# A change to a kernel

A Trainium2 kernel in Tile. Each change is traced through the code before it is run; then its result is given, and at the end why.

## The reference

~~~python
import numpy as np
def setup_inputs():
    batch, heads, seq, dim = 8, 12, 512, 64
    return {
        "Q": np.random.randn(batch, heads, seq, dim).astype(np.float32),
        "K": np.random.randn(batch, heads, seq, dim).astype(np.float32),
        "V": np.random.randn(batch, heads, seq, dim).astype(np.float32),
    }
def reference(Q: np.ndarray, K: np.ndarray, V: np.ndarray) -> np.ndarray:
    Q_feat = np.maximum(0, Q)
    K_feat = np.maximum(0, K)
    KV = np.einsum('bhkd,bhkv->bhdv', K_feat, V)
    K_sum = np.sum(K_feat, axis=2)
    numerator = np.einsum('bhqd,bhdv->bhqv', Q_feat, KV)
    denominator = np.einsum('bhqd,bhd->bhq', Q_feat, K_sum)
    return (numerator / (denominator[:, :, :, None] + 1e-10)).astype(np.float32)
import numpy as _np_drawn
_drawn = setup_inputs
def setup_inputs():
    _np_drawn.random.seed(103631162)
    return _drawn()
~~~

## The kernel

This version passes the check below.

~~~python
from concourse import mybir
import concourse.bass as bass
import concourse.tile as tile
def kernel_body(
    tc: tile.TileContext,
    Q: bass.AP,
    K: bass.AP,
    V: bass.AP,
    out: bass.AP,
):
    nc = tc.nc
    B, H, S, D = Q.shape
    assert D == 64
    P = 128
    D1, D4 = D + 1, D + 4
    R = S * 4 // P
    RQ = 2 * R
    U = RQ // 2
    NO = B * H // 8
    assert NO * 8 == B * H and R == 16
    RING = 6
    NOUT = 11
    RUNS = (1,) * 11
    HEAD = 5
    fp32 = mybir.dt.float32
    bf16 = mybir.dt.bfloat16
    Act = mybir.ActivationFunctionType
    Alu = mybir.AluOpType
    PE, PL, VE, AC, SP = nc.tensor, nc.gpsimd, nc.vector, nc.scalar, nc.sync
    def view(X):
        return X.rearrange("b h s d -> (b h s d)").rearrange("(n p f) -> n p f", p=P, f=RQ * D)
    Qr, Kr, Vr, Or = view(Q), view(K), view(V), view(out)
    def sb(name, shape, dt):
        return nc.alloc_sbuf_tensor(name, shape, dt)[:]
    handles = []
    def sems(*names):
        new = [nc.alloc_semaphore(n) for n in names]
        handles.extend(new)
        return new
    ident = sb("ident", [P, P], bf16)
    ident32 = sb("ident32", [P, P], fp32)
    mask_k = sb("mask_k", [P, 2], fp32)
    mask_v = sb("mask_v", [P, 2], fp32)
    mask_h = sb("mask_h", [P, 8, 2], fp32)
    k_all = sb("k_all", [P, RING, RQ, D], bf16)
    v_all = sb("v_all", [P, RING, RQ, D], bf16)
    q_all = sb("q_all", [P, RING + 1, U * P], bf16)
    o_sb = [sb(f"o_sb{i}", [P, RQ, D], fp32) for i in range(NOUT)]
    k8, v8 = o_sb[0], o_sb[1]
    q_sb = sb("q_sb", [P, U, P], bf16)
    qt_sb = sb("qt_sb", [P, U, P], bf16)
    kf = [sb(f"kf{i}", [P, R, 2, D], bf16) for i in range(2)]
    vo_all = sb("vo", [P, 2, R, 2, D4], bf16)
    vo = [vo_all[:, i] for i in range(2)]
    kvd = sb("kvd", [P, 8, 2 * D1], bf16)
    ot = sb("ot", [P, U, 8, 16], fp32)
    own = sb("own", [P, U, 8, 2], fp32)
    den = sb("den", [P, RQ], fp32)
    rec = [sb(f"rec{i}", [P, RQ], fp32) for i in range(2)]
    ps_kv = nc.alloc_psum_tensor("ps_kv", [P, 2, 512], fp32)[:]
    ps_q = [nc.alloc_psum_tensor(f"ps_q{i}", [P, 512], fp32)[:] for i in range(2)]
    ps_o = [nc.alloc_psum_tensor(f"ps_o{i}", [P, 1024], fp32)[:] for i in range(2)]
    ps_den = ps_q[1][:, 0:256].rearrange("p (u h c) -> p u h c", u=U, h=8)
    ID, STG, PR0, PR1, DEN, NRM0, NRM1, DV = sems(
        "id", "stg", "pr0", "pr1", "den", "nrm0", "nrm1", "dv")
    VC, KVD, OT = sems("vc", "kvd", "ot")
    CQ0, CQ1, CK0, CK1, CB0, CB1, CD, CO0, CO1 = sems(
        "cq0", "cq1", "ck0", "ck1", "cb0", "cb1", "cd", "co0", "co1")
    landed = {}
    ALL, LAST = sems("all", "last")
    stored = [sems(f"st{o}")[0] if o + NOUT < NO else ALL if o < NO - 2 else LAST for o in range(NO)]
    def land(name):
        landed[name], = sems(name)
        return landed[name]
    PE.addr_align(256, offset=0, max_nops=0)
    for eng, to, X, c in ((SP, k8, Kr, "k0"), (AC, v8, Vr, "v0")):
        d = eng.dma_start(out=to.rearrange("p r d -> p (r d)"), in_=X[0]).then_inc(land(c), 16)
        tc.no_tile_sem_insts.add(d.ins.name)
    tc.close()
    tc.compile()
    PL.addr_align(128, offset=112, max_nops=0)
    VE.addr_align(128, offset=120, max_nops=0)
    PL.dma_start(out=q_all[:, RING], in_=Qr[0], single_packet=True).then_inc(land("q0"), 16)
    run_of = {0: 0}
    def slot(o):
        return (o - 1) % RING if o > 0 else RING
    def load(o, n):
        last, to = o + n - 1 - RING, slot(o)
        for X, tile_, c, freed in ((Kr, k_all, "k", PR1), (Vr, v_all, "v", VC), (Qr, q_all, "q", None)):
            if last > 0 and freed:
                PL.wait_ge(freed, last + 1)
            t = tile_ if c == "q" else tile_.rearrange("p n r d -> p n (r d)")
            PL.dma_start(out=t[:, to:to + n], in_=X[o:o + n].rearrange("n p f -> p n f"),
                         single_packet=True).then_inc(land(f"{c}{o}"), 16)
        for i in range(o, o + n):
            run_of[i] = o
    def store(eng, o):
        eng.wait_ge(NRM1, o + 2)
        kw = {"single_packet": True} if eng is PL else {}
        eng.dma_start(out=Or[o], in_=o_sb[(o + 2) % NOUT].rearrange("p r d -> p (r d)"), **kw).then_inc(stored[o], 16)
    PL.memset(ident, 0.0).then_inc(ID, 1)
    PL.wait_ge(ID, 1)
    PL.affine_select(out=ident, in_=ident, compare_op=Alu.not_equal, fill=1.0, base=0,
                     pattern=[[-1, P]], channel_multiplier=1).then_inc(ID, 1)
    o, done = 1, 0
    for n in RUNS:
        while done < o + n - 1 - RING - HEAD + 1:
            store(PL, done)
            done += 1
        load(o, n)
        o += n
    assert o == NO
    for i in range(done, NO - 2):
        store(PL, i)
    for i in range(NO - 2, NO):
        store(SP, i)
    seen = set()
    def arrived(eng, c, o):
        s = landed[f"{c}{run_of[o]}"]
        if (eng.engine, s.num) not in seen:
            seen.add((eng.engine, s.num))
            eng.wait_ge(s, 16)
    def back(j):
        for v in range(8):
            t = PE.transpose(ps_o[j][:, P * v:P * v + P], ot[:, 8 * j + v].rearrange("p h c -> p (h c)"), ident32)
        t.then_inc((CB0, CB1)[j], 1)
    def into(i):
        PE.wait_ge(STG, i)
        for j in range(2):
            if j:
                PE.wait_ge(DEN, i)
            dst = ps_q[j].bitcast(bf16).rearrange("p (u f) -> p u f", u=U // 2)
            for u in range(U // 2):
                if j and u == U // 2 - 1:
                    PE.wait_ge(VC, i)
                t = PE.transpose(dst[:, u], q_sb[:, j * (U // 2) + u], ident)
            t.then_inc((CQ0, CQ1)[j], 1)
        for g in range(2):
            PE.wait_ge((PR0, PR1)[g], i)
            for r in range(R):
                for half in range(2):
                    rows = slice(64 * half, 64 * half + 64)
                    t = PE.matmul(ps_kv[:, half, 0:2 * (D + 2)].rearrange("p (t d) -> p t d", t=2),
                                  kf[g][rows, r].rearrange("p s d -> p (s d)"), vo[g][rows, r, :, 1:D4 - 1],
                                  start=(g == 0 and r == 0), stop=(g == 1 and r == R - 1), skip_group_check=True)
            t.then_inc((CK0, CK1)[g], 1)
    def turn(i):
        with PE.If(i < NO + 1):
            into(i)
        PE.wait_ge(OT, i)
        back(0)
        back(1)
        PE.wait_ge(KVD, i)
        for u in range(U):
            t = PE.matmul(ps_den[:, u], qt_sb[:, u], kvd[:, :, 0:2 * D1:2 * D1 - 1],
                          start=True, stop=True, skip_group_check=True)
        t.then_inc(CD, 1)
        q = qt_sb.rearrange("p u (h c) -> p u h c", h=8)
        for j in range(2):
            PE.wait_ge((NRM0, NRM1)[j], i)
            ps = ps_o[j].rearrange("p (h u c) -> p h u c", h=4, u=U)
            for h in range(4):
                t = PE.matmul(ps[:, h], kvd[:, 4 * j + h, 1:2 * D + 1], q[:, :, 4 * j + h, :],
                              start=True, stop=True, skip_group_check=True)
            t.then_inc((CO0, CO1)[j], 1)
    with PE.Fori(1, NO + 2) as i:
        turn(i)
    def v_rows(o, g):
        rows = slice(R * g, R * g + R)
        return v_all[:, slot(o), rows] if o > 0 else v8[:, rows]
    def k_rows(o, g):
        rows = slice(R * g, R * g + R)
        return k_all[:, slot(o), rows] if o > 0 else k8[:, rows]
    def v_scalar(o):
        arrived(AC, "v", o)
        if o == 0:
            AC.wait_ge(ID, 5)
        AC.activation(vo[0][:, :, 1, 2:D + 2], v_rows(o, 0), Act.Copy, scale=mask_v[:, 1:2]).then_inc(VC, 1)
    v_scalar(0)
    for o in range(NO):
        for j in range(2):
            AC.wait_ge((CQ0, CQ1)[j], o + 1)
            AC.activation(qt_sb[:, j * (U // 2):(j + 1) * (U // 2)],
                          ps_q[j].bitcast(bf16).rearrange("p (u f) -> p u f", u=U // 2), Act.Relu)
        AC.wait_ge(CK1, o + 1)
        for s in range(2):
            for c in range(2):
                t = AC.copy(
                    kvd[64 * c:64 * c + 64, s::2, c * D1:c * D1 + D1].rearrange("p (g t) d -> p g t d", t=2),
                    ps_kv[64 * s:64 * s + 64, :, 0:2 * (D + 2)].rearrange(
                        "p g (t d) -> p g t d", t=2)[:, :, :, c:c + D1])
        t.then_inc(KVD, 1)
        if o + 1 < NO:
            v_scalar(o + 1)
        for j in range(2):
            AC.wait_ge((CO0, CO1)[j], o + 1)
            t = AC.copy(ot[:, :, 4 * j:4 * j + 4],
                        ps_o[j].rearrange("p (h u c) -> p u h c", h=4, u=U))
        t.then_inc(OT, 1)
    AC.wait_ge(KVD, NO)
    AC.wait_ge(DEN, NO + 1)
    AC.sem_inc(KVD, 1)
    def prep(o, g):
        arrived(VE, "k", o)
        for s in range(2):
            VE.tensor_scalar(kf[g][:, :, s, :], k_rows(o, g), scalar1=0.0,
                             scalar2=mask_k[:, s:s + 1], op0=Alu.max, op1=Alu.mult)
        arrived(VE, "v", o)
        for t in range(1 + g):
            if t and o:
                VE.wait_ge(DV, 2 * o + DV0)
            x = VE.tensor_scalar(vo[g][:, :, t, 2:D + 2], v_rows(o, g), scalar1=mask_v[:, t:t + 1],
                                 scalar2=None, op0=Alu.mult)
        x.then_inc((PR0, PR1)[g], 1)
    def stage(o):
        arrived(VE, "q", o)
        VE.tensor_copy(q_sb.rearrange("p u f -> p (u f)"), q_all[:, slot(o)]).then_inc(STG, 1)
    def norm(o):
        dst = o_sb[(o + 2) % NOUT]
        if o >= NOUT:
            VE.wait_ge(stored[o - NOUT], 16)
        if o == NO - 1:
            VE.wait_ge(DV, 2 * o + 2 + DV0)
        if o == NOUT - 1:
            VE.wait_ge(VC, 1)
        for j in range(2):
            rs = slice(R * j, R * j + R)
            VE.wait_ge((CB0, CB1)[j], o + 2)
            VE.tensor_tensor(dst[:, rs], ps_o[j].rearrange("p (r d) -> p r d", d=D),
                             rec[o % 2][:, rs].unsqueeze(2).to_broadcast([P, R, D]),
                             op=Alu.mult).then_inc((NRM0, NRM1)[j], 1)
    def denominators(o):
        VE.wait_ge(CD, o + 1)
        VE.scalar_tensor_tensor(
            own.rearrange("p u h c -> p u (h c)"), ps_den.rearrange("p u h c -> p u (h c)"), 1e-10,
            mask_h.rearrange("p h c -> p (h c)").unsqueeze(1).to_broadcast([P, U, 16]),
            op0=Alu.add, op1=Alu.mult).then_inc(DEN, 1)
        VE.wait_ge(DEN, o + 2)
        VE.tensor_reduce(out=den.rearrange("p (u c) -> p u c", c=2), in_=own.rearrange("p u h c -> p u c h"),
                         op=Alu.add, axis=mybir.AxisListType.X).then_inc(DV, 1)
        VE.wait_ge(DV, 2 * o + 1 + DV0)
        VE.reciprocal(rec[o % 2], den).then_inc(DV, 1)
    VE.memset(kvd.rearrange("p h d -> p (h d)").bitcast(fp32), 0.0).then_inc(DEN, 1)
    VE.memset(ot.rearrange("p u h c -> p (u h c)"), 0.0).then_inc(OT, 1)
    VE.wait_ge(ID, 2)
    VE.tensor_copy(ident32, ident).then_inc(ID, 1)
    VE.wait_ge(ID, 3)
    VE.tensor_reduce(out=mask_v, in_=ident32.rearrange("p (a t b) -> p t a b", a=2, t=2),
                     op=Alu.add, axis=mybir.AxisListType.XY).then_inc(ID, 1)
    VE.tensor_reduce(out=mask_k, in_=ident32.rearrange("p (t s b) -> p s t b", t=4, s=2),
                     op=Alu.add, axis=mybir.AxisListType.XY).then_inc(NRM0, 1)
    VE.tensor_reduce(out=mask_h, in_=ident32.rearrange("p (h b) -> p h b", h=8).unsqueeze(2).to_broadcast([P, 8, 2, 16]),
                     op=Alu.add, axis=mybir.AxisListType.X).then_inc(NRM1, 1)
    VE.wait_ge(ID, 4)
    VE.tensor_copy(vo_all.rearrange("p g r t d -> p (g r) t d")[:, :, :, 1:D4 - 1][:, :, :, 0:D + 2:D1],
                   mask_v.unsqueeze(1).unsqueeze(3).to_broadcast([P, 2 * R, 2, 2])).then_inc(ID, 1)
    DV0 = 0
    VE.wait_ge(ID, 5)
    prep(0, 0)
    prep(0, 1)
    stage(0)
    for o in range(NO):
        if o + 1 < NO:
            VE.wait_ge(CK0, o + 1)
            prep(o + 1, 0)
            stage(o + 1)
        if o > 0:
            norm(o - 1)
        denominators(o)
        if o + 1 < NO:
            prep(o + 1, 1)
    norm(NO - 1)
    SP.wait_ge(CO1, NO + 1)
    SP.wait_ge(ALL, 16 * (NOUT - 2))
    SP.wait_ge(LAST, 32)
    used = sorted(s.num for s in handles)
    assert used == list(range(used[0], used[-1] + 1))
    SP.sem_clear(range(used[0], used[-1] + 1))
_INS = ['Q', 'K', 'V']
_OUTS = [((8, 12, 512, 64), 'float32')]
def kernel(**inputs):
    import numpy as _np
    import concourse.bacc as _bacc
    import concourse.tile as _tile
    from concourse import mybir as _mybir
    from concourse.bass_utils import run_bass_kernel_spmd as _run
    nc = _bacc.Bacc("TRN2", target_bir_lowering=False, num_devices=1)
    arrays, args = {}, []
    for name in _INS:
        a = _np.ascontiguousarray(inputs[name])
        if a.dtype.kind in "iu":
            a = a.astype(_np.int64)
        arrays[f"in_{name}_dram"] = a
        args.append(nc.dram_tensor(f"in_{name}_dram", a.shape, _mybir.dt.from_np(a.dtype), kind="ExternalInput").ap())
    for i, (shape, dtype) in enumerate(_OUTS):
        dt = _mybir.dt.from_np(_np.dtype(dtype))
        args.append(nc.dram_tensor(f"out_{i}_dram", shape, dt, kind="ExternalOutput").ap())
    with _tile.TileContext(nc) as tc:
        kernel_body(tc, *args)
    r = _run(nc, [arrays], core_ids=[0])
    got = tuple(r.results[0][f"out_{i}_dram"] for i in range(len(_OUTS)))
    return got[0]
~~~

## The check

Each version is built for the chip and then run in the instruction-level simulator with its race detector on. The run must end, and the outputs must be finite and agree with the reference within bounds. A version can fail by a data race, a semaphore race, a deadlock, NaN or inf, wrong values, a read of memory that it has not written, or a refusal by the build. The simulator fills memory that was never written with NaN and refuses most reads of bytes that still belong to an earlier tile. Tile gives a tile its slot at its first write; tiles of one tag take their slots in the order in which the code first writes them, while other ready work may be reordered; a deadlock over slots is found when the kernel is built.

## Change 1, to the kernel above

~~~diff
--- before.py
+++ after.py
@@ -61,13 +61,14 @@
     ps_q = [nc.alloc_psum_tensor(f"ps_q{i}", [P, 512], fp32)[:] for i in range(2)]
     ps_o = [nc.alloc_psum_tensor(f"ps_o{i}", [P, 1024], fp32)[:] for i in range(2)]
     ps_den = ps_q[1][:, 0:256].rearrange("p (u h c) -> p u h c", u=U, h=8)
+    ALL, LAST = sems("all", "last")
+    GONE, = sems("gone")
     ID, STG, PR0, PR1, DEN, NRM0, NRM1, DV = sems(
         "id", "stg", "pr0", "pr1", "den", "nrm0", "nrm1", "dv")
     VC, KVD, OT = sems("vc", "kvd", "ot")
     CQ0, CQ1, CK0, CK1, CB0, CB1, CD, CO0, CO1 = sems(
         "cq0", "cq1", "ck0", "ck1", "cb0", "cb1", "cd", "co0", "co1")
     landed = {}
-    ALL, LAST = sems("all", "last")
     stored = [sems(f"st{o}")[0] if o + NOUT < NO else ALL if o < NO - 2 else LAST for o in range(NO)]
     def land(name):
         landed[name], = sems(name)
@@ -112,6 +113,7 @@
     assert o == NO
     for i in range(done, NO - 2):
         store(PL, i)
+    PL.sem_inc(GONE, 1)
     for i in range(NO - 2, NO):
         store(SP, i)
     seen = set()
@@ -271,11 +273,13 @@
             prep(o + 1, 1)
     norm(NO - 1)
     SP.wait_ge(CO1, NO + 1)
+    SP.wait_ge(GONE, 1)
+    used = sorted(s.num for s in handles if s.num not in (ALL.num, LAST.num))
+    assert used == list(range(used[0], used[-1] + 1))
+    SP.sem_clear(range(used[0], used[-1] + 1))
     SP.wait_ge(ALL, 16 * (NOUT - 2))
     SP.wait_ge(LAST, 32)
-    used = sorted(s.num for s in handles)
-    assert used == list(range(used[0], used[-1] + 1))
-    SP.sem_clear(range(used[0], used[-1] + 1))
+    SP.sem_clear(range(ALL.num, LAST.num + 1))
 _INS = ['Q', 'K', 'V']
 _OUTS = [((8, 12, 512, 64), 'float32')]
 def kernel(**inputs):
~~~

### Trace

1. The diff, hunk by hunk.
- Hunk 1: `ALL, LAST` are allocated first, then a new semaphore `GONE`, then the rest. Semaphore numbers shift; no buffer or bank changes.
- Hunk 2: `PL.sem_inc(GONE, 1)` follows the last `store(PL, i)`.
- Hunk 3: SP gains `wait_ge(GONE, 1)`. The clear is split: all but `ALL`, `LAST` are cleared before the waits on `ALL` and `LAST`; those two are cleared after.

2. Numbers. NO = 12, NOUT = 11. `stored[0]` is `st0`, `stored[1..9]` is `ALL` (9 stores, 144 = `16 * (NOUT - 2)`), `stored[10..11]` is `LAST` (32). In the `RUNS` loop the bound is `o - 11 + 1`; it first exceeds 0 at o = 11, so store 0 precedes load 11. Stores 1 to 9 follow on PL, each behind `wait_ge(NRM1, o + 2)`, the last at 11. SP's stores wait for NRM1 at 12 and 13.

3. Does the assert hold? The original assert shows consecutive allocation. `ALL`, `LAST` take the first two numbers, and `GONE` through the last `land` name form one run. `range(ALL.num, LAST.num + 1)` covers exactly two. One more semaphore is a trivial addition.

4. What did the old order give? The clear stood behind `ALL` at 144. That count needs store 9 to complete, and store 9 was issued after PL passed `NRM1 >= 11`. So every PL wait (ID, PR1, VC, NRM1) preceded the clear. With the clear moved up, can it zero NRM1 while PL still has a wait on it pending? `SP.wait_ge(GONE, 1)` is the replacement.

5. Does `GONE` carry that order? `sem_inc` is a sequencer instruction. The Trainium skill's page "PSUM — Partial Sum Buffer" warns that such an increment is no completion signal: it only follows dispatch of earlier instructions. What is needed here is less than completion: only that PL's waits have been met. The last PL instructions are waits and DMA starts. The Trainium skill's page "DMA: Bandwidth & Descriptors" states that a DMA's semaphore wait happens on the issuing sequencer before dispatch. So once the sequencer reaches the increment, the wait `NRM1 >= 11` of store 9 is behind it, as are those of the loads. PL's only datapath work, `memset` and `affine_select`, increments ID, which VE consumed at the start. `GONE` has one increment, one wait, and the clear follows that wait on SP.

6. Are DMA increments in flight onto the cleared range? Stores 1 to 11 may still be running, but they increment `ALL` and `LAST`, which are excluded. `st0` is in the range: `norm(11)` has `VE.wait_ge(stored[0], 16)` before its writes, whose NRM1 increment to 13 gates `store(SP, 11)`, ahead of the clear. Landing semaphores: each load is a run of 1, and `arrived(VE, ...)` waits for k, v, q of every o from 0 to 11 at 16, all before `norm(11)`.

7. PE's waits and increments. In the last turn, i = 13, `into` is skipped; PE waits OT 13, KVD 13, NRM0 13, NRM1 13, and increments CB0, CB1, CD, CO0, CO1. `SP.wait_ge(CO1, NO + 1)` waits for 13, attached to PE's final matmul. These lines are unchanged, and the store waits never covered turn 13's tail: `LAST` depends only on NRM1 at 13. `CO1` at 13 orders that tail, and it still stands before the clear.

8. AC's tail: `wait_ge(KVD, 12)`, `wait_ge(DEN, 13)`, `sem_inc(KVD, 1)`. KVD reaches 13 only by that increment; PE waits for it in turn 13 before CO1 reaches 13. AC's waits on CQ, CK, CO and its OT increment lie earlier, OT 13 being waited by PE.

9. VE's tail. `norm(11)` waits DV 24 (the last reciprocal), VC, CB0 and CB1 at 13, then increments NRM0 and NRM1 to 13; both are waited by PE in turn 13. STG 12, PR0 12, PR1 12 and VC 12 are waited by PE in turn 12. DEN 13 is waited by VE and AC. No VE increment is left outstanding.

10. Second clear. Other waiters on `ALL` or `LAST`? `norm` uses `stored[o - NOUT]` only at o = 11, index 0. SP alone waits on them, at their full counts, then clears. The stores read `o_sb` and touch nothing that the early clear alters. No cycle: `GONE` needs NRM1 at 11, which depends on SP only for its first K load, issued at the start.

11. Weighing. The riskiest new action is the early clear of NRM1, PR1 and VC against PL's waits; `SP.wait_ge(GONE, 1)` closes it. In-flight store increments go to the two excluded semaphores, `st0` being covered by `norm(11)`. The version is expected to pass.

Verdict before the run: it passes the check (chance of passing: 85 in 100).

### Result

The version passed the check.

## Why change 1 passed

A near version failed with a semaphore race:

~~~text
SemaphoreRace: SP (I-775) waits for semaphore $100 all >= 129, which can be met part-way through Pool (I-140) (incremented it to 16), Pool (I-142) (incremented it to 32), Pool (I-144) (incremented it to 48), Pool (I-146) (incremented it to 64), Pool (I-148) (incremented it to 80), Pool (I-150) (incremented it to 96), Pool (I-152) (incremented it to 112), Pool (I-154) (incremented it to 128), Pool (I-156) (incremented it to 144): on hardware the wait may pass before all of it has landed.
~~~

From that version to this one:

~~~diff
--- before.py
+++ after.py
@@ -63,4 +63,5 @@
     ps_den = ps_q[1][:, 0:256].rearrange("p (u h c) -> p u h c", u=U, h=8)
     ALL, LAST = sems("all", "last")
+    GONE, = sems("gone")
     ID, STG, PR0, PR1, DEN, NRM0, NRM1, DV = sems(
         "id", "stg", "pr0", "pr1", "den", "nrm0", "nrm1", "dv")
@@ -113,4 +114,5 @@
     for i in range(done, NO - 2):
         store(PL, i)
+    PL.sem_inc(GONE, 1)
     for i in range(NO - 2, NO):
         store(SP, i)
@@ -272,10 +274,11 @@
     norm(NO - 1)
     SP.wait_ge(CO1, NO + 1)
-    SP.wait_ge(ALL, 16 * (NOUT - 2) - 15)
+    SP.wait_ge(GONE, 1)
     used = sorted(s.num for s in handles if s.num not in (ALL.num, LAST.num))
     assert used == list(range(used[0], used[-1] + 1))
     SP.sem_clear(range(used[0], used[-1] + 1))
-    SP.wait_ge(ALL, 16 * (NOUT - 2)).then_inc(ALL, -16 * (NOUT - 2))
-    SP.wait_ge(LAST, 32).then_inc(LAST, -32)
+    SP.wait_ge(ALL, 16 * (NOUT - 2))
+    SP.wait_ge(LAST, 32)
+    SP.sem_clear(range(ALL.num, LAST.num + 1))
 _INS = ['Q', 'K', 'V']
 _OUTS = [((8, 12, 512, 64), 'float32')]
~~~

The change moves the clear of most semaphores ahead of the completion of the stores. The place most at risk is that early `SP.sem_clear`, which zeroes NRM1, PR1 and VC, all waited on by PL. Before the change, `ALL` at 144 ordered it behind PL's last wait, `NRM1 >= 11` of store 9. Now `PL.sem_inc(GONE, 1)` follows store 9 and `SP.wait_ge(GONE, 1)` precedes the clear: one increment, one wait. The stores still in flight increment only `ALL` and `LAST`, which are cleared after the waits at 144 and 32.

The near version sought the same order with `SP.wait_ge(ALL, 16 * (NOUT - 2) - 15)`, which is 129 = 8 × 16 + 1: the ninth store must have begun to count. The message refuses that wait by SP (I-775): 129 can be met part-way through the nine Pool increments, I-140 to I-156, likely stores 1 to 9. The rule comes from the message and agrees with the Trainium skill's page "DMA: Bandwidth & Descriptors": only the full count means that the data has landed, and DMA semaphores are waited at multiples of 16. That wait guarded a clear and no data read, so harm on a chip from it is not shown; not run. The simulator pass settles nothing about the chip.

The trace in hindsight. Steps 4 and 5 decided it: they named the order that `ALL` at 144 used to give and showed that `SP.wait_ge(GONE, 1)` restores it, since for stores 1 to 9 only PL's waits, not their completion, must precede the clear. Step 6 closed the in-flight increments, `st0` through `norm(11)`. One detail of step 9 is false: `norm(11)` does not wait on VC, since `if o == NOUT - 1:` holds at o = 10 and the wait is `norm(10)`'s; the conclusion stands, as PE waits for VC at 12 in turn 12. Step 3 inferred consecutive semaphore numbers from the original assert, as the allocator is not printed; in the build the new assert held for all but `ALL` and `LAST`. The result also shows that the race detector raised nothing against a sequencer `sem_inc` behind DMA starts as the signal that orders PL's earlier waits before the clear; on a chip this is not run.

To carry over. When a semaphore clear is moved ahead of a DMA completion wait, list the other engines' waits that the completion used to order before it, and check that a new signal follows the last of them. Check that this signal is not a count that DMAs in flight on a shared semaphore can meet part-way through their increments, since such a wait is refused as a semaphore race; an increment that the wait does not count is safe when it is ordered after the wait or after the increments that the wait counts.
